# A change to a kernel

A Trainium2 kernel in raw Bass. Each change is traced through the code before it is run; then its result is given, and at the end why.

## The inputs

From the reference program:

~~~python
D_MODEL = 1024
BATCH = 1
SEQ = 512
DEPTH = 2
DEC_BATCH = 8
DEC_SEQ = 1
PAST_LEN = 4096
PAGE_SIZE = 128
N_EVEN = (DEPTH + 1) // 2
N_ODD = DEPTH // 2
D_A = D_MODEL // 2
D_B = D_MODEL // 2
N_HEADS = 8
HEAD_DIM = D_A // N_HEADS
N_KV_HEADS = 2
Q_PER_KV = N_HEADS // N_KV_HEADS
IDX_HEADS = 8
IDX_DIM = 64
TOPK_MAX = 256
Q_BLOCK = 128
N_BUCKETS = 32
REL_MAX_EXACT = N_BUCKETS // 2
REL_MAX_DIST = 128
RG_BLOCKS = 8
RG_BLOCK = D_B // RG_BLOCKS
RG_CONV = 4
RG_C = 8.0
D_C = D_MODEL
CHUNK = 128
C_GROUPS = 8
C_GROUP_DIM = D_C // C_GROUPS
D_FF = 256 * ((8 * D_MODEL // 3 + 255) // 256)
FFN_CONV = 3
EPS = 1e-6
AB_SPLITS = (N_HEADS * HEAD_DIM, N_KV_HEADS * HEAD_DIM, N_KV_HEADS * HEAD_DIM,
             IDX_HEADS * IDX_DIM, IDX_DIM, IDX_HEADS, D_B, D_B)
P_AB = sum(AB_SPLITS)
kernel_name = 'hybrid_dsa_rglru_gmlp_step'
~~~

The reference program's inputs, by name, type and shape:

~~~text
x_prompt: float32 [1, 512, 1024]
x_sample: float32 [8, 1, 1024]
cache_k: float32 [1, 320, 128, 2, 64]
cache_v: float32 [1, 320, 128, 2, 64]
cache_idx_k: float32 [1, 320, 128, 64]
state_rglru_h: float32 [1, 8, 512]
state_rglru_conv: float32 [1, 8, 3, 512]
state_ffn_conv: float32 [2, 8, 2, 2816]
page_table: int32 [8, 32]
norm_mix: float32 [2, 1024]
norm_ffn: float32 [2, 1024]
norm_final: float32 [1024]
rel_bias: float32 [32, 8]
w_in_ab: float32 [1, 1024, 2376]
w_out_ab: float32 [1, 1024, 1024]
rg_conv_w: float32 [1, 4, 512]
rg_conv_b: float32 [1, 512]
rg_wa: float32 [1, 8, 64, 64]
rg_ba: float32 [1, 512]
rg_wx: float32 [1, 8, 64, 64]
rg_bx: float32 [1, 512]
rg_lambda: float32 [1, 512]
w_in_c: float32 [1, 1024, 2048]
b_in_c: float32 [1, 2048]
sgu_norm: float32 [1, 1024]
sgu_w: float32 [1, 8, 128, 128]
sgu_b: float32 [1, 8, 128]
w_out_c: float32 [1, 1024, 1024]
ffn_w_up: float32 [2, 1024, 5632]
ffn_conv_w: float32 [2, 3, 2816]
ffn_conv_b: float32 [2, 2816]
ffn_w_down: float32 [2, 2816, 1024]
~~~

## The kernel

This version passes the check below. Parts that the changes do not touch are left out, as marked.

~~~python
import math
from contextlib import ExitStack
import numpy as np
import concourse.bass as bass
from concourse import mybir
ACT = mybir.ActivationFunctionType
ALU = mybir.AluOpType
AX = mybir.AxisListType
F32 = mybir.dt.float32
F32R = mybir.dt.float32r
BF16 = mybir.dt.bfloat16
I32 = mybir.dt.int32
P = 128
# ... lines 14 to 36 left out
NK = 2 * P + 1
NP = NK + 5
BIG = 1e30
OUT, GONE = -3.0e38, -3.4e38
# ... lines 41 to 44 left out
    at, out = 0, {}
# ... lines 46 to 67 left out
def build_step(nc, ins, outs):
    (wstream, x_t, vec, rg_w, h0, conv0, ffn0, pages, page2, cache_kv, cache_i, rel, rel4, sgu_w, sgu_b,
     sgu_w0, sgu_b0, c_ident, c_dist, c_blocks, c_pick, c_slots) = ins
    y_o, k_o, v_o, ki_o, h_o, c_o, cv_o, f_o = outs
    with ExitStack() as ctx:
        sem = lambda name: ctx.enter_context(nc.semaphore(name))
        base = 16512
        limit = nc.sbuf_usable_end
        def at(name, shape, dt, offset):
            size = int(np.prod(shape[1:])) * (2 if dt == BF16 else 4)
            assert offset % 32 == 0 and offset + size <= limit, (name, offset, size, limit)
            return nc.alloc_sbuf_tensor_at(name, shape, dt, offset=offset)
# ... lines 80 to 114 left out
        o_relu = o
# ... lines 116 to 121 left out
        o_wi = o
# ... lines 123 to 134 left out
        pp = at("pp", [P, 2, NK], F32, o); o += 2112
# ... lines 136 to 143 left out
        assert o <= o_tmp, (o, o_tmp)
        dist = at("dist", [32, 640], F32, o_gg)
        fneg = at("fneg", [8, 640], F32, o_gg + 2560)
        relt = at("relt", [32, 8], F32, o_gg + 5632)
        blocks = at("blocks", [P, 2, P], F32, o_gg + 5696)
        rr, ii, th = (at(n, [P, 4, T], F32, o_xn + 8320 * i) for i, n in enumerate(("rr", "ii", "th")))
        xc = at("xc", [P, 4, T], F32, o_tmp + 8192)
        q1 = at("q1", [P, 4, T], F32, o_xr)
        wax = at("wax", [P, 2, 4, P], F32, o_qi)
        ikt = [at(f"ikt{i}", [P, 4, P], F32, o_tmp + 2048 * i) for i in range(4)]
        kv = at("kv", [P, 4, 4, 2 * P], F32, o_ik)
        mrow = at("mrow", [P, DEC * 8], F32, o_relu + 7232)
        kst = at("kst", [P, DEC, 2 * P], F32, o_whl + SLAB * 4)
        o = o_whl + 3 * SLAB * 4
        qpad = at("qpad", [P, DEC * P + P], F32, o)
        dge = at("dge", [P, 16, 33], F32, o + 4608)
        pts = at("pts", [P, 4, P], F32, o + 4608)
        slots = at("slots", [P, 2 * P], F32, o + 6720)
        hot_b = at("hot_b", [P, 16, 32], F32, o_qi)
        hott = at("hott", [P, 2, NK], F32, o_qi + 2048)
        pickb = [at(f"pickb{n}", [P, P * (n + 1)], BF16, o_qi + 4128 + P * n * (n + 1)) for n in range(NCH)]
        identb = at("identb", [P, P], BF16, o_qi + 4128 + P * 20)
        o = o_tmp
        i1 = at("i1", [P, NK], I32, o)
        eq = at("eq", [P, NK], F32, o); o += 1056
        i2 = at("i2", [P, NK], I32, o)
        pre = at("pre", [P, NK], F32, o); o += 1056
        hi_k = at("hi_k", [P, NK], F32, o)
        diag = at("diag", [P, 2, P], F32, o)
        gt = at("gt", [P, NK], F32, o); o += 1056
        lo_k = at("lo_k", [P, NK], F32, o); o += 1056
        cmpb = at("cmpb", [P, NK], BF16, o); o += 544
        ptab = at("ptab", [P, NP], BF16, o); o += 544
        past_end = at("past_end", [P, 2 * P], BF16, o); o += 512
        inrow = at("inrow", [P, 2 * P], BF16, o); o += 512
        inrow2 = [at(f"inrow2_{n}", [P, 2 * P], BF16, o + 512 * n) for n in range(2)]; o += 1024
# ... lines 180 to 186 stand in the diff
        gab = at("gab", [P, 16, 2], F32, o); o += 128
        grow = at("grow", [P, 16], F32, o); o += 64
        gpos = at("gpos", [P, 16], F32, o); o += 64
        row2 = at("row2", [P, 16], I32, o); o += 64
        pnew = at("pnew", [P, 2, 32], F32, o); o += 256
        assert o <= o_wi + 2080
        sm = at("sm", [P, 32], F32, o_win)
        cell = lambda n, k=1: sm[:, n:n + k]
        zero1, mid1, quart1, t_hi, t_lo, need, base1, row_end = (cell(n) for n in range(8))
        bis_d = [cell(8), cell(9)]
        thr_u = [cell(18), cell(19)]
        s_min, s_sum, s_rec, last2 = cell(10, 2), cell(12, 2), cell(14, 2), cell(16, 2)
        picks = at("picks", [P, 2 * P + 32 + 33], F32, o_st)
        pick15 = picks[:, 0:2 * P].rearrange("p (n c) -> p n c", n=2)
        headsel, dthr = picks[:, 2 * P:2 * P + 32], picks[:, 2 * P + 32:2 * P + 65]
        o = o_st + 1408
        pt = at("pt", [P, DEC], I32, o)
        rows = at("rows", [P, DEC], I32, o + 32)
        h0s = at("h0s", [P, 4, DEC], F32, o + 64)
        cst = at("cst", [P, 4, 27], F32, o + 224)
        hst = at("hst", [P, 4, 1 + DEC], F32, o + 672)
        sameb = at("sameb", [P, P], BF16, o + 832)
        beforeb = at("beforeb", [P, P], BF16, o + 1088)
        pg2 = at("pg2", [P, 2], I32, o + 1344)
        pgi = at("pgi", [P, 2, 2], I32, o + 1376)
        pgf = at("pgf", [P, 2, 2], F32, o + 1408)
        pgc = at("pgc", [P, 2, 2], F32, o + 1440)
        cntb = at("cntb", [P, 8], BF16, o + 1472)
        epsc = at("epsc", [P, 1], F32, o_st + 1408 + 1600 + 128)
        lg = [at(f"lg{i}", [P, SEQ], F32, o_relu + 2048 * i) for i in range(2)]
        pr = [at(f"pr{i}", [P, SEQ], F32, o_relu + 4096 + 2048 * i) for i in range(2)]
        ptt = [at(f"ptt{i}", [P, SEQ], F32, o_xn + 24960 + 2048 * i) for i in range(2)]
        ao = [at(f"ao{i}", [P, 512], F32, o_xn + 24960 + 4096 + 2048 * i) for i in range(2)]
        vn = at("vn", [P, NCH, P], F32, o_kid)
        atr = at("atr", [P, 4, T], F32, o_xr)
# ... lines 222 to 236 left out
        w_hi, w_lo, slab_done = sem("w_hi"), sem("w_lo"), sem("slab_done")
        a_free, b_free = sem("a_free"), sem("b_free")
# ... lines 239 to 264 left out
        d_kvi, d_bytok, col_new, d_sc2, d_late = (sem("d_kvi"), sem("d_scores_by_token"), sem("col_new"), sem("d_sc2"),
                                                  sem("d_late"))
# ... lines 267 to 278 left out
        conv_rg, wax0, gate_mm = sem("conv_rg"), sem("wax_zero"), sem("gate_mm")
        sp_e, sp_z, sp_l, sp_c = sem("sp_e"), sem("sp_z"), sem("sp_l"), sem("sp_c")
        sig_done, th_done, ex_done, e_done, sqrt_done = (sem("sig_done"), sem("th_done"), sem("ex_done"),
# ... lines 282 to 313 left out
        for rnd in range(9, 13):
            ROUND[rnd] = (2 * (rnd - 9), 2 * (rnd - 9) + 1)
        for rnd in range(13, 17):
            ROUND[rnd] = (8 + 2 * (rnd - 13), 9 + 2 * (rnd - 13))
        for rnd in range(17, 33):
            ROUND[rnd] = (rnd - 1,)
        heads = lambda rnd: ROUND.get(rnd, ())
        LAST = {i // 8: rnd for rnd in ROUND for i in ROUND[rnd] if i % 8 == 7}
# ... lines 322 to 325 left out
        keys = ps[:, 7, 0:NK]
        tied, before_me = ps[:, 7, 264:265], ps[:, 7, 265:266]
        @block.sync
        def _(sp):
            sp.dma_start(vecs[:], vec).then_inc(d_vec, 16)
            def load(s, slot, n=8):
                sp.dma_start(w_raw[slot][:, 0:n, :],
                             wstream[s, :, 0:n * 256].rearrange("p (k c) -> p k c", c=256)).then_inc(landed[slot], 16)
            load(0, 0)
            for g in range(4):
                sp.dma_start(res[:, 2 * g:2 * g + 2, :], x_t[:, 2 * g:2 * g + 2, :]).then_inc(d_x[g], 16)
            for dst, src, done in ((relt, rel, d_tab), (dist, c_dist, d_tab), (ident, c_ident, d_c)):
                sp.dma_start(dst[:], src).then_inc(done, 16)
            load(1, 1)
            for dst, src, done in ((pt, pages, d_pt), (pg2, page2, d_const),
                                   (blocks, c_blocks, d_const), (picks, c_pick, d_const), (h0s, h0, d_rgs)):
                sp.dma_start(dst[:], src).then_inc(done, 16)
            for s in range(2, 10):
                sp.wait_ge(w_hi, s - 1)
                sp.wait_ge(w_lo, s - 1)
                load(s, s % 2)
                if s == 3:
                    sp.wait_ge(f_ev, 2)
                    sp.dma_start(scratch.ap(), fneg[:].rearrange("p (a c) -> p a c", a=1).broadcast_to((8, P, 640)))\
                        .then_inc(d_scr, 16)
                if s == 5:
                    sp.wait_ge(d_scr, 16)
                    for h in range(2):
                        sp.dma_start(tab[:].rearrange("p (j h) c -> p h j c", h=2)[:, h],
                                     bass.AP(scratch.ap().tensor, 4 * h * P * 640 + P - 1,
                                             [[639, P], [P * 640, 4], [1, SEQ]])).then_inc(d_tabs, 16)
                if s == 7:
                    sp.wait_ge(a_free, 4)
                    sp.wait_ge(b_free, 4)
                    sp.dma_start(k_o, kt[:]).then_inc(d_kvi, 16)
                    sp.dma_start(v_o, vt[:]).then_inc(d_kvi, 16)
                    sp.dma_start(ki_o, kid[0:64, :]).then_inc(d_kvi, 16)
            sp.wait_ge(w_hi, 9)
            sp.wait_ge(w_lo, 9)
# ... lines 365 to 380 stand in the diff
            sp.wait_ge(hst_done, 1)
            sp.dma_start(h_o, hst[:]).then_inc(d_out, 16)
            sp.dma_start(c_o, cst[:]).then_inc(d_out, 16)
            sp.wait_ge(x_lo, 16)
            sp.dma_start(st[:], ffn0[0]).then_inc(d_st, 16)
            def load_loop(first, n):
                with sp.Fori(0, n // 2) as i:
                    for r in range(2):
                        s = first + r + i * 2
                        sp.wait_ge(w_hi, s - 1)
                        sp.wait_ge(w_lo, s - 1)
                        src = wstream[bass.ds(s, 1), :, :].rearrange("a p (k c) -> p (a k) c", c=256)
                        sp.dma_start(w_raw[r][:], src).then_inc(landed[r], 16)
            def load_down(first):
                with sp.Fori(0, 2) as i:
                    for r in range(6):
                        s = first + r + i * 6
                        sp.wait_ge(w_hi, s - 1)
                        sp.wait_ge(w_lo, s - 1)
                        n = 6 if r % 3 == 2 else 8
                        src = wstream[bass.ds(s, 1), :, 0:n * 256].rearrange("a p (k c) -> p (a k) c", c=256)
                        sp.dma_start(w_raw[r % 2][:, 0:n, :], src).then_inc(landed[r % 2], 16)
            load_loop(12, S0["down0"] - 12)
            load_down(S0["down0"])
            sp.wait_ge(gbuf_free, NF + 2)
            sp.dma_start(f_o[0], ost[:]).then_inc(d_f0, 16)
            sp.wait_ge(h_lo, NF)
            sp.dma_start(st[:], ffn0[1]).then_inc(d_st, 16)
            load_loop(S0["in_c"], 8 + 4 + NF)
            load_down(S0["down1"])
            sp.wait_ge(gbuf_free, 2 * (NF + 2))
            sp.dma_start(f_o[1], ost[:]).then_inc(d_f0, 16)
            for k in range(KT_D):
                sp.wait_ge(y_done, k + 1)
                sp.dma_start(y_o[:, k, :], yt[:, k, :]).then_inc(d_out, 16)
            sp.wait_ge(d_f0, 32)
# ... lines 417 to 419 left out
        def _(act):
# ... lines 421 to 448 left out
            def gelu_of(g):
                act.wait_ge(b_free, g + 1)
# ... lines 451 to 462 left out
            for g in range(10):
                if g < 9:
                    if g >= 1:
                        act.wait_ge(slab_done, g)
# ... lines 467 to 491 left out
            for n in range(8):
                w, j = n % 2, n // 2
                act.wait_ge(gate_mm, n + 1)
                act.activation(halves((rr if w == 0 else ii)[:, j, :]), ps[:, 3 + 2 * (n % 2):5 + 2 * (n % 2), 0:HT],
                               ACT.Sigmoid, bias=col("rg_ba" if w == 0 else "rg_bx", j)).then_inc(sig_done, 1)
            act.wait_ge(sp_c, 1)
            act.wait_ge(sig_done, 8)
# ... lines 499 to 527 left out
            for rnd in range(9, NROUNDS):
                for i in heads(rnd):
                    p_exp(i)
                for i in heads(rnd - 1):
                    p_turned(i)
                for blk in range(NCH - 1):
                    if rnd == LAST[blk] + 4:
# ... lines 535 to 543 left out
            def sample_exp(n):
                act.wait_ge(smin_done, n + 1)
                act.activation(pp[:, n, :], ps[:, n, 0:NK], ACT.Exp, scale=-1.0, bias=s_min[:, n:n + 1],
# ... lines 547 to 565 left out
            act.wait_ge(slab_done, 10)
            act.wait_ge(pv_mm, 1)
            split(11, 1)
            def split_next(s, n=8):
                if s + 2 < NSLABS:
                    act.wait_ge(slab_done, s + 1)
# ... lines 572 to 575 left out
            def group_squares(name, norm, g):
                act.wait_ge(b_free, G0[name] + g + 1)
# ... lines 578 to 580 left out
            def out_stage(name, norm, fill):
# ... lines 582 to 584 left out
                act.wait_ge(slab_done, S0[name] + 4)
# ... lines 586 to 590 left out
            def up_stage(layer):
                name = f"up{layer}"
                with act.Fori(0, NF // 2) as i:
                    for r in range(2):
                        s = S0[name] + r + i * 2
                        f = layer * NF + r + i * 2
                        act.wait_ge(slab_done, s + 1)
# ... lines 598 to 629 left out
            for g in range(8):
# ... lines 631 to 642 left out
                if g == 7:
                    act.wait_ge(slab_done, S0["out_c"])
                    for k in range(2):
                        fill_high(4, k, ut[:, k, :], z_done, k + 1)
                act.wait_ge(b_free, G0["in_c"] + g + 1)
# ... lines 648 to 664 left out
        def _(pe):
            def use_slab(slot, parity, s, first, last, xhi, xlo, k0=0, nk=8, x_wait=None, middle=None):
# ... lines 667 to 683 left out
                ins.then_inc(slab_done, 1)
            def free(g):
                pe.wait_ge(a_free, g - 1)
                pe.wait_ge(b_free, g - 1)
# ... lines 688 to 704 left out
            def index_product(i):
                blk, h = i // 8 + 1, i % 8
                rows_ = slice(64 * (h % 2), 64 * (h % 2) + 64)
                if i == 0:
                    pe.wait_ge(a_free, 3)
                    pe.wait_ge(b_free, 3)
# ... lines 711 to 762 left out
                    if piece[1] < 8:
                        unit(u)
                    if piece[1] > 0:
                        score_unit(u - 1)
                if g == 9 and step == 12:
                    turn_values()
            def turn_values():
                pe.wait_ge(ev_a, NUNITS_I - 1)
                for n in range(NCH):
                    ins = pe.transpose(ps[:, 4, n * P:(n + 1) * P], vt[:, n * P:(n + 1) * P], ident[:])
                ins.then_inc(vn_tr, 1)
            def by_tiles(s, a_ready, b_ready, beside, g, x_wait=None):
                slot = s % 2
                pe.wait_ge(w_lo, s + 1)
                for t in range(2):
                    if g >= 1:
                        pe.wait_ge(a_free if t == 0 else b_free, a_ready if t == 0 else b_ready)
                    for k in range(8):
                        if x_wait is not None and t == 0:
                            pe.wait_ge(x_wait, k + 1)
                        wh = w_h[slot][:, k, t * P:(t + 1) * P]
                        wl = w_l[slot][:, k, t * P:(t + 1) * P]
                        for h in range(2):
                            out = ps[:, 2 * t + h, 0:HT]
                            pe.matmul(out, wh, xh[:, k, h * HT:(h + 1) * HT], start=(k == 0), stop=False)
                            pe.matmul(out, wh, xl[:, k, h * HT:(h + 1) * HT], start=False, stop=False)
                        for h in range(2):
                            ins = pe.matmul(ps[:, 2 * t + h, 0:HT], wl, xh[:, k, h * HT:(h + 1) * HT], start=False,
                                            stop=(k == 7))
                        if k == 7:
                            ins.then_inc(half_done if t == 0 else slab_done, 1)
                        beside(g, 8 * t + k)
            for g in range(10):
                by_tiles(g, g, g, beside, g, x_lo if g == 0 else None)
            pe.wait_ge(a_free, 10)
            pe.wait_ge(b_free, 10)
# ... lines 799 to 805 stand in the diff
                if n >= 2:
                    pe.wait_ge(sig_done, n - 1)
                for h in range(2):
# ... lines 809 to 815 stand in the diff
                    .then_inc(cnt_mm, 1)
            def p_pair(w):
                blk, nk = w // 4, P * (w // 4 + 1)
                if w == 0:
                    pe.wait_ge(pick_b, 2)
                if w == 1:
                    pe.wait_ge(vn_ev, 1)
                if w % 4 == 0 and blk >= 1:
                    pe.wait_ge(topk_done, blk)
                for i in (2 * w, 2 * w + 1):
                    m = i % 8
                    rows_ = slice(64 * (m % 2), 64 * (m % 2) + 64)
                    if i >= 3:
                        pe.wait_ge(lg_done, i - 2)
                    pe.matmul(ps[:, i % 3, 0:nk], qt[rows_, m // 2, blk * P:(blk + 1) * P], kt[rows_, 0:nk],
                              start=True, stop=False)
                for i in (2 * w, 2 * w + 1):
                    pe.matmul(ps[:, i % 3, 0:nk], identb[:], pickb[blk][:], start=False, stop=True).then_inc(qk_done, 1)
            def p_turn(i):
                pe.wait_ge(p_done, i + 1)
                if i >= 2:
                    pe.wait_ge(pt_ev, i - 1)
                for n in range(i // 8 + 1):
                    ins = pe.transpose(ps[:, 3 + i % 2, n * P:(n + 1) * P], pr[i % 2][:, n * P:(n + 1) * P], ident[:])
                ins.then_inc(pt_mm, 1)
            def p_values(i):
                blk, m = i // 8, i % 8
                pe.wait_ge(pt_ev, i + 1)
                if m == 0 and blk >= 2:
                    pe.wait_ge(at_ev, blk - 1)
                for n in range(blk + 1):
                    ins = pe.matmul(ps[:, 5 + blk % 2, 64 * m:64 * m + 64], ptt[i % 2][:, n * P:(n + 1) * P],
                                    vn[:, n, 64 * (m % 2):64 * (m % 2) + 64], start=(n == 0), stop=(n == blk))
                ins.then_inc(ap_mm, 1)
            def p_out(blk):
                pe.wait_ge(ao_done, blk + 1)
                for j in range(4):
                    ins = pe.transpose(ps[:, 5 + blk % 2, j * P:(j + 1) * P], ao[blk % 2][:, j * P:(j + 1) * P], ident[:])
                ins.then_inc(at_tr, 1)
            def p_work(rnd):
                for i in heads(rnd + 1):
                    if i % 2 == 0:
                        p_pair(i // 2)
                for i in heads(rnd - 1):
                    p_turn(i)
                for i in heads(rnd - 2):
                    p_values(i)
                for blk in range(NCH - 1):
                    if rnd == LAST[blk] + 4:
# ... lines 865 to 870 stand in the diff
            pe.matmul(tied, beforeb[:], cntb[:, 3:4], start=False, stop=True).then_inc(tie_mm, 1)
            p_work(32)
            pe.wait_ge(sel_cnt, 2)
            pe.matmul(before_me, beforeb[:], cntb[:, 4:5], start=True, stop=True).then_inc(base_mm, 1)
            for rnd in range(33, NROUNDS):
                p_work(rnd)
            pe.wait_ge(in_row, 2)
            for i in range(16):
                n, h, s4 = i // 8, i // 4 % 2, i % 4
                s = 4 * n + s4
                rows_ = slice(32 * (s // 2), 32 * (s // 2) + 32)
                if i < 3:
                    pe.wait_ge(lg_done, 32)
                else:
                    pe.wait_ge(g_free, i - 2)
                pe.matmul(ps[:, i % 3, 0:NP], inrow2[s % 2][rows_, h * P:(h + 1) * P], ptab[rows_, :], start=True,
                          stop=True).then_inc(g_mm, 1)
            p_out(NCH - 1)
            pe.wait_ge(hot_done, 1)
            pe.wait_ge(at_ev, NCH)
            for q in range(4):
                ins = pe.transpose(ps[:, 6, q * P:(q + 1) * P], hot_b[:, 4 * q:4 * q + 4, :].rearrange("p s j -> p (s j)"),
                                   ident[:])
            ins.then_inc(hot_mm, 1)
            def keys_turn(q):
                pe.wait_ge(kv_in[q], 64)
                if q < 2:
                    pe.wait_ge(pt_ev, 32)
                else:
                    pe.wait_ge(kt_ev, q - 1)
                for s4 in range(4):
                    ins = pe.transpose(ps[:, 3 + q % 2, s4 * P:(s4 + 1) * P], kv[:, q, s4, 0:P], ident[:])
                ins.then_inc(kt_mm, 1)
            def sample_logits(n):
                pe.wait_ge(hot_ev, 1)
                pe.wait_ge(kt_ev, 2 * n + 2)
# ... lines 907 to 909 left out
                pe.wait_ge(d_late, 32)
                pe.wait_ge(d_const, 48)
                out = ps[:, n, 0:NK]
                pe.matmul(out, relb[:], hott[:, n, :], start=True, stop=False)
                pe.matmul(out[:, 2 * P - 1:NK], pick15[:, n, :], last2, start=False, stop=False)
                for s4 in range(4):
                    s = 4 * n + s4
                    pe.matmul(out[:, 2 * P:NK], qpad[:, s * P:(s + 1) * P], kt[:, SEQ + s:SEQ + s + 1], start=False, stop=False)
# ... lines 918 to 945 left out
            def first_slabs(name, norm):
                g = G0[name]
                free(g)
                use_slab(0, 0, S0[name], True, True, xh, xl, x_wait=(x_lo, 8 * FILL[name]),
                         middle=lambda: stats(norm, (acc_done, 3 * norm + 3), (a_free, g), (b_free, g)))
# ... lines 951 to 987 left out
            def beside_u(g, step):
                if g == 4 and step == 9:
                    stats(3, (acc_done, 12), (a_free, G0["in_c"] + 4), (b_free, G0["in_c"] + 4))
# ... lines 991 to 1014 left out
            pe.wait_ge(b_free, G0["out_c"])
# ... lines 1016 to 1021 left out
        def _(dve):
# ... lines 1023 to 1068 left out
            def evac_b(g):
                dve.wait_ge(slab_done, g + 1)
# ... lines 1071 to 1083 left out
                ins.then_inc(b_free, 1)
# ... lines 1085 to 1133 left out
            def convolution():
                dve.wait_ge(a_free, 8)
                dve.wait_ge(b_free, 8)
# ... lines 1137 to 1161 left out
                ts(pgi[:, 0, :], pg2[:], 4, None, ALU.logical_shift_right)
                ch.link(ts(pgi[:, 1, :], pg2[:], 15, None, ALU.bitwise_and))
                ch.link(dve.tensor_copy(pgf[:], pgi[:]))
                ts(pgc[:, 0, :], pgf[:, 0, :], float(16 * P), None, ALU.mult)
                ch.link(ts(pgc[:, 1, :], pgf[:, 1, :], float(P), None, ALU.mult))
            def page_terms_out():
                dve.tensor_copy(ptab[:, NK:NK + 1], col("chunk", 0))
                dve.tensor_copy(ptab[:, NK + 1:NK + 3], pgc[:, :, 0])
                tt(ptab[:, NK + 3:NK + 4], pgc[:, 0, 1:2], pgc[:, 0, 0:1], ALU.subtract)
                ch.link(tt(pgf[:, 0, 0:1], pgc[:, 1, 1:2], pgc[:, 1, 0:1], ALU.subtract))
                ts(ptab[:, NK + 4:NK + 5], pgf[:, 0, 0:1], float(-P), None, ALU.add).then_inc(page_terms, 1)
            rounds = {4: (0, 0, 4), 5: (4, 6, 2), 6: (4, 5, 2), 7: (4, 6, 3), 8: (0, 0, 1), 9: (4, 3, 0)}
            q = 0
            for g in range(10):
                if g < 9:
                    split(g + 1, (g + 1) % 2)
                if g == 0:
                    norm_scale(0)
                    dve.wait_ge(d_pt, 16)
                    ts(rows[:], pt[:], 4.0, col("row_mod4", 0), ALU.mult, ALU.add).then_inc(rows_done, 1)
                if g == 3:
                    dve.wait_ge(wi_tr, 1)
                    dve.tensor_copy(win[:], ps[:, 7, 0:32].rearrange("p (n h) -> p n h", h=8)).then_inc(wi_nat, 1)
                    dve.wait_ge(wi_nat, 1)
                    for i in range(12):
                        if i == 5:
                            evac_a(g)
                        accumulate(i)
                if g == 4:
                    sample_operands()
                    for i in range(12, 24):
                        if i == 20:
                            evac_a(g)
                        accumulate(i)
                    dve.wait_ge(wib_mm, 1)
                    dve.tensor_copy(wib[:].rearrange("p b h -> p (b h)"), ps[:, 7, 0:64]).then_inc(wib_ev, 1)
# ... lines 1198 to 1203 stand in the diff
                    if half == 1 and g not in (3, 4):
                        evac_a(g)
                    if g >= 4:
                        topk_rounds(q, rounds[g][half])
                        q += rounds[g][half]
                    for b in range(DEC):
                        if sample_scored(b) == 2 * g + half:
                            last = score(b)
                if g == 9:
                    dve.wait_ge(vn_tr, 1)
                    dve.wait_ge(d_kvi, 48)
                    dve.tensor_copy(vn[:].rearrange("p n c -> p (n c)"), ps[:, 4, :]).then_inc(vn_ev, 1)
                evac_b(g)
                if g == 6:
                    page_columns()
                if g >= 4:
                    topk_rounds(q, rounds[g][2])
                    q += rounds[g][2]
# ... lines 1222 to 1228 stand in the diff
            page_terms_out()
            assert q == 3 * ROUNDS
            dve.wait_ge(pstep, 2)
            for n in range(2):
                wide = qpad[:, 4 * P * n:4 * P * n + 640].rearrange("p (s c) -> p s c", c=160)
                for h in range(2):
                    part = slice(64 * h, 64 * h + 64)
                    ins = dve.tensor_copy(wide[part, :, 4 * h:4 * h + 4],
                                          qt[part, :, SEQ + 4 * n:SEQ + 4 * n + 4].rearrange("p j s -> p s j"))
            ins.then_inc(qpad_done, 1)
            def key_halves():
                bits = sc2[:].bitcast(I32)
                dve.wait_ge(d_sc2, 32)
                ch.link(ts(sc2[:], sc2[:], 0.0, None, ALU.add))
                ch.link(ts(i1[:], bits, 31, -2 ** 31, ALU.arith_shift_right, ALU.bitwise_or))
                ch.link(tt(i2[:], bits, i1[:], ALU.bitwise_xor))
                ch.link(ts(i1[:], i2[:], 16, 65535, ALU.logical_shift_right, ALU.bitwise_and))
                dve.tensor_copy(keys, i1[:])
                dve.tensor_copy(hi_k[:], i1[:])
                ch.link(ts(i2[:], i2[:], 65535, None, ALU.bitwise_and))
                ch.link(dve.tensor_copy(lo_k[:], i2[:]))
            weight = lambda k: float(2 ** (15 - k)) if k < 16 else 0.0
            threshold = lambda k: mid1 if k == 0 else quart1 if k == 1 else thr_u[k % 2]
            def compare(rnd):
                half, k = divmod(rnd, 16)
                if k >= 2:
                    dve.wait_ge(u_done_b, 15 * half + k - 1)
                stt(cmpb[:], keys, zero1 if k == 0 else bis_d[(rnd - 1) % 2], threshold(k).broadcast_to((P, NK)),
                    ALU.subtract, ALU.is_ge, accum_out=cntb[:, rnd % 2:rnd % 2 + 1]).then_inc(cmp_done, 1)
                if k >= 1:
                    stt(thr_u[(k + 1) % 2], threshold(k), weight(k + 1) - weight(k), bis_d[(rnd - 1) % 2], ALU.add,
                        ALU.add).then_inc(u_done_b, 1)
            def decide(rnd):
                dve.wait_ge(cnt_mm, rnd + 1)
                ch.link(ts(bis_d[rnd % 2], counts[:, rnd % 2:rnd % 2 + 1], TOPK_S - 0.5, weight(rnd % 16), ALU.is_ge,
                           ALU.mult))
            def found(dst, half):
                dve.wait_ge(u_done_b, 15 * (half + 1))
                ch.link(tt(dst, thr_u[0], bis_d[1], ALU.add))
            def rg_share(j):
                dve.wait_ge(th_done, j + 1)
                dve.wait_ge(ex_done, j + 1)
                stt(th[:, j, :], q1[:, j, :], 1.0, th[:, j, :], ALU.add, ALU.mult).then_inc(e_done, 1)
            def rg_scan():
                dve.wait_ge(ex_done, 8)
                dve.wait_ge(u_done, 4)
                for j in range(4):
                    dve.tensor_tensor_scan(xc[:, j, 0:SEQ], rr[:, j, 0:SEQ], ii[:, j, 0:SEQ], 0.0, ALU.mult, ALU.add)\
                        .then_inc(hs_done, 1)
                dve.wait_ge(d_rgs, 16)
                ch.link(tt(xc[:, :, SEQ:T], rr[:, :, SEQ:T], h0s[:], ALU.mult))
                tt(xc[:, :, SEQ:T], xc[:, :, SEQ:T], ii[:, :, SEQ:T], ALU.add).then_inc(hs_done, 1)
            def p_logits(i):
                blk, m, nk = i // 8, i % 8, P * (i // 8 + 1)
                if i == 0:
                    dve.wait_ge(d_tabs, 32)
                dve.wait_ge(qk_done, i + 1)
                if i >= 2:
                    dve.wait_ge(p_done, i - 1)
                dve.tensor_tensor_reduce(lg[i % 2][:, 0:nk], ps[:, i % 3, 0:nk], tab[:, m, SEQ - nk:SEQ], 1.0, 3.4e38,
                                         ALU.add, ALU.min, nmin[:, i % 2:i % 2 + 1]).then_inc(lg_done, 1)
            def p_divide(blk):
                dve.wait_ge(ap_mm, 8 * (blk + 1))
                dve.wait_ge(p_done, 8 * (blk + 1))
                ch.link(dve.reciprocal(sumr[:, blk, :], sumr[:, blk, :]))
                tt(ao[blk % 2][:].rearrange("p (h d) -> p h d", d=64),
                   ps[:, 5 + blk % 2, :].rearrange("p (h d) -> p h d", d=64),
                   sumr[:, blk, :].rearrange("p (h a) -> p h a", a=1).broadcast_to((P, 8, 64)), ALU.mult).then_inc(ao_done, 1)
            key_halves()
# ... lines 1298 to 1305 stand in the diff
                for i in heads(rnd):
                    p_logits(i)
                decide(rnd)
                if rnd == 15:
                    found(t_hi, 0)
                    ch.link(ts(hi_k[:], hi_k[:], t_hi, 65536.0, ALU.subtract, ALU.mult))
                    ch.link(tt(keys, hi_k[:], lo_k[:], ALU.add))
            found(t_lo, 1)
            all_ones = ones[:, 0:1].broadcast_to((P, NK))
            ts(gt[:], keys, t_lo, 0.0, ALU.is_gt, ALU.add, accum_out=cntb[:, 2:3])
            ts(eq[:], keys, t_lo, 0.0, ALU.is_equal, ALU.add, accum_out=cntb[:, 3:4]).then_inc(sel_cnt, 1)
            dve.wait_ge(sel_cnt, 1)
            ch.link(dve.tensor_tensor_scan(pre[:], all_ones, eq[:], 0.0, ALU.mult, ALU.add))
            p_logits(31)
            dve.wait_ge(tie_mm, 1)
            ch.link(ts(need, tied, -1.0, float(TOPK_S), ALU.mult, ALU.add))
            ch.link(stt(pre[:], pre[:], need, eq[:], ALU.is_le, ALU.mult))
            stt(eq[:], pre[:], 0.0, gt[:], ALU.add, ALU.add, accum_out=cntb[:, 4:5]).then_inc(sel_cnt, 1)
            dve.wait_ge(sel_cnt, 2)
            ch.link(dve.tensor_tensor_scan(pre[:], all_ones, eq[:], 0.0, ALU.mult, ALU.add))
            for n in range(2):
                dve.tensor_copy(hott[:, n, 2 * P:NK], col("new0", 0))
            ts(last2[:, 0:1], eq[:, 2 * P:NK], BIG, None, ALU.mult)
            ts(last2[:, 1:2], eq[:, 2 * P:NK], -BIG, BIG, ALU.mult, ALU.add).then_inc(last_done, 1)
            dve.wait_ge(base_mm, 1)
            dve.wait_ge(page_terms, 1)
            dve.wait_ge(d_late, 32)
            ts(base1, before_me, 0.0, None, ALU.add)
            ch.link(stt(row_end, before_me, 0.0, cntb[:, 4:5], ALU.add, ALU.add))
            ts(ptab[:, 0:NK], pre[:], base1, None, ALU.add)
            ch.link(ts(past_end[:], slots[:], row_end, None, ALU.is_ge))
            ch.link(stt(inrow[:], slots[:], base1, past_end[:], ALU.is_ge, ALU.subtract))
            for n in range(2):
                ts(inrow2[n][:], inrow[:], col("even", n), None, ALU.mult).then_inc(in_row, 1)
            for i in range(16):
                h, q = i // 4 % 2, i // 4
# ... lines 1342 to 1344 left out
                ts(cmpb[:], ps[:, i % 3, 0:NK], col("slot", h), 0.0, ALU.is_le, ALU.add, accum_out=loc[:, i:i + 1])
                dve.tensor_copy(gcol[:, i, :], ps[:, i % 3, NK:NP]).then_inc(g_free, 1)
# ... lines 1347 to 1360 left out
            def sample_least(n):
                dve.wait_ge(sl_mm, n + 1)
                dve.tensor_reduce(s_min[:, n:n + 1], ps[:, n, 0:NK], AX.X, ALU.min).then_inc(smin_done, 1)
            def sample_weights(n):
                dve.wait_ge(sexp_done, n + 1)
                ch.link(dve.reciprocal(s_rec[:, n:n + 1], s_sum[:, n:n + 1]))
                ts(pnew[:, n, :], headsel, pp[:, n, 2 * P:NK], s_rec[:, n:n + 1], ALU.mult, ALU.mult)
# ... lines 1368 to 1388 left out
            def add_group(name, g):
                dve.wait_ge(slab_done, S0[name] + (g + 1) * (3 if name[:4] == "down" else 1))
# ... lines 1391 to 1394 left out
                ins.then_inc(b_free, 1)
# ... lines 1396 to 1403 left out
            def out_stage(name, norm, fill, gains):
                for g in range(4):
# ... lines 1406 to 1408 left out
                    if g == 1:
                        dve.wait_ge(b_free, G0[name] + 2)
                        dve.wait_ge(x_lo, 8 * fill)
                        scaled(norm, fill, gains, (0, 1, 2))
                    if g == 3:
                        dve.wait_ge(b_free, G0[name] + 4)
# ... lines 1415 to 1420 left out
            def up_stage(layer):
                name = f"up{layer}"
                dve.wait_ge(d_st, 16 * (layer + 1))
                with dve.Fori(0, NF // 2) as i:
                    ch.enter(i, 4)
                    for r in range(2):
# ... lines 1427 to 1429 left out
                        dve.wait_ge(slab_done, s + 1)
# ... lines 1431 to 1436 left out
                        tt(halves(hf[r][:]), u, halves(rstd[:]), ALU.mult).then_inc(b_free, 1)
# ... lines 1438 to 1446 left out
                        dve.wait_ge(b_free, g + 1)
# ... lines 1448 to 1451 left out
            def down_stage(layer, norm):
                name = f"down{layer}"
                for q in range(12):
# ... lines 1455 to 1459 left out
                    if q % 3 == 2 and layer == 0:
                        dve.wait_ge(b_free, G0[name] + g + 1)
# ... lines 1462 to 1476 left out
            def gate(k):
                dve.wait_ge(gelu_b, 2 + 8 + k + 1)
                dve.wait_ge(mix_ev, k + 1)
                tt(ut[:, k, SEQ:T], ut[:, k, SEQ:T], zs[:, k, :], ALU.mult)
                tt(ut[:, k, 0:SEQ], ut[:, k, 0:SEQ], vtc[:, k, 0:SEQ], ALU.mult).then_inc(z_done, 1)
            for g in range(8):
                dst, j = (vtc, 2 * g) if g < 4 else (ut, 2 * g - 8)
                for t in range(2):
# ... lines 1485 to 1487 left out
                    else:
                        dve.wait_ge(slab_done, S0["in_c"] + g + 1)
                    tt(halves(dst[:, j + t, :]), grp(g % 2 if g < 4 else 0, t), halves(rstd[:]), ALU.mult)\
                        .then_inc(a_free if t == 0 else b_free, 1)
# ... lines 1492 to 1504 left out
                    if g == 7 and t == 0:
                        gate(4)
                        gate(5)
# ... lines 1508 to 1511 left out
                if g == 5:
                    gate(0)
                    gate(1)
                if g == 6:
                    gate(2)
                    gate(3)
            gate(6)
            gate(7)
# ... lines 1520 to 1526 left out
        def _(pool):
# ... lines 1528 to 1534 left out
            pool.memset(pick[0][:], 0.0).then_inc(pstep, 1)
            pool.memset(xr[:, :, 0:3], 0.0)
            pool.wait_ge(pstep, 1)
            pool.affine_select(out=pick[0][:], in_=pick[0][:], compare_op=ALU.is_ge, fill=BIG, base=0,
                               pattern=[[-1, P]], channel_multiplier=1).then_inc(causal, 1)
            pool.wait_ge(d_const, 48)
            pool.tensor_copy(sameb[:], blocks[:, 0, :])
            pool.tensor_copy(beforeb[:], blocks[:, 1, :]).then_inc(blocks_b, 1)
            for j in range(4):
                pool.dma_start(xr[:, j, 3 + SEQ:].rearrange("p (b c) -> p b c", c=4)[:, :, 0:3], conv0[:, j])\
                    .then_inc(d_rgc, 16)
            pool.wait_ge(rows_done, 1)
            for b in range(2):
                gather(ik, cache_i, b, s_ik)
            pool.memset(qibd[:], 0.0).then_inc(d_bef0, 1)
            for blk in range(1, NCH):
                pool.wait_ge(score_acc, 8 * blk)
                part = pick[blk][:, blk * P:(blk + 1) * P]
                pool.affine_select(out=part, in_=part, compare_op=ALU.is_ge, fill=OUT, base=0,
                                   pattern=[[-1, P]], channel_multiplier=1).then_inc(causal, 1)
            pool.wait_ge(prep, 1)
            pool.wait_ge(idx_mm, 24)
            pool.memset(wax[:], 0.0).then_inc(wax0, 1)
            for b in range(2, 7):
                pool.wait_ge(tr_done, 4 * (b - 1))
                gather(ik, cache_i, b, s_ik)
            pool.wait_ge(a_free, 8)
            pool.wait_ge(b_free, 8)
            pool.wait_ge(d_rgc, 64)
            pool.tensor_copy(cst[:, :, 0:3], xr[:, :, SEQ:SEQ + 3])
            quads = xr[:, :, 3 + SEQ:].rearrange("p j (b c) -> p j b c", c=4)
            for j in range(4):
                ins = pool.tensor_copy(cst[:, j, 3:].rearrange("p (b c) -> p b c", c=3), quads[:, j, :, 1:4])
            ins.then_inc(xr_st, 1)
            pool.wait_ge(tr_done, 24)
            gather(ik, cache_i, 7, s_ik)
# ... lines 1571 to 1577 stand in the diff
            pool.wait_ge(slab_done, 10)
            pool.memset(qpad[:], 0.0).then_inc(pstep, 1)
            pool.wait_ge(conv_rg, 4)
            pool.wait_ge(sig_done, 8)
            for j in range(4):
                pool.tensor_tensor(ii[:, j, :], ii[:, j, :], xc[:, j, :], ALU.mult).then_inc(ix_done, 1)
            pool.wait_ge(sqrt_done, 1)
            pool.wait_ge(ix_done, 4)
            for j in range(4):
                pool.tensor_tensor(ii[:, j, :], ii[:, j, :], th[:, j, :], ALU.mult).then_inc(u_done, 1)
            for q in range(4):
                pool.wait_ge(rows2_done, q + 1)
                for s4 in range(4):
                    i = 4 * q + s4
                    pool.indirect_dma_start(out=kv[:, q, s4, :], out_offset=None, in_=cache_kv,
                                            in_offset=bass.IndirectOffsetOnAxis(ap=row2[:, i:i + 1], axis=0)).then_inc(kv_in[q], 16)
            pool.wait_ge(hs_done, 5)
            pool.tensor_copy(hst[:], xc[:, :, SEQ - 1:T]).then_inc(hst_done, 1)
            pool.wait_ge(gelu_b, 2)
            for j in range(4):
                pool.tensor_tensor(gg[:, j, :], gg[:, j, :], xc[:, j, :], ALU.mult).then_inc(rg_done, 1)
            pool.wait_ge(rg_done, 4)
            for k in range(4):
                fill_low(1, k, gg[:, k, :], None, 0)
            for j in range(4):
                pool.wait_ge(ap_hi, j + 1)
                pool.tensor_tensor(xl[:, 4 + j, 0:SEQ], atr[:, j, 0:SEQ], xh[:, 4 + j, 0:SEQ].bitcast(F32), ALU.subtract)\
                    .then_inc(ap_lo, 1)
            def up_stage(layer, fill, norm):
                for k in range(KT_D):
                    fill_low(fill, k, xn[k % 3][:], None, 0)
                pool.wait_ge(stat_mm, norm + 1)
                pool.wait_ge(d_st, 16 * (layer + 1))
                pool.wait_ge(d_out, 16 * 2)
                if layer == 1:
                    pool.wait_ge(d_f0, 16)
# ... lines 1614 to 1642 left out
def shape_constants():
# ... lines 1644 to 1660 left out
    slots = np.repeat(np.arange(2 * P, dtype=np.float32)[None], P, 0)
# ... lines 1662 to 1664 left out
    return ident, dist, blocks, picks, slots, np.concatenate([mod4, extra], 1)
def kernel(**a):
# ... lines 1667 to 1692 left out
    ident, dist, blocks, picks, slots, columns = shape_constants()
    rel4 = np.zeros((P, P), np.float32)
    for s4 in range(4):
        rel4[32 * s4:32 * s4 + 32, 32 * s4:32 * s4 + 8] = a["rel_bias"]
# ... lines 1697 to 1700 left out
    inputs = {
# ... lines 1702 to 1713 left out
        "rel4": rel4,
# ... lines 1715 to 1718 left out
        "c_ident": ident, "c_dist": dist, "c_blocks": blocks, "c_pick": picks, "c_slots": slots,
# ... lines 1720 to 1740 left out
~~~

## The check

Each version is built for the chip and then run in the instruction-level simulator with its race detector on. The run must end, and the outputs must be finite and agree with the reference within bounds. A version can fail by a data race, a semaphore race, a deadlock, NaN or inf, wrong values, a read of memory that it has not written, or a refusal by the build. The simulator fills memory that was never written with NaN and refuses most reads of bytes that still belong to an earlier tile.

## Change 1, to the kernel above

~~~diff
--- before.py
+++ after.py
@@ -180,7 +180,7 @@
         o1 = at("o1", [P, DEC, 8], F32, o); o += 256
         relb = at("relb", [P, P], F32, o); o += 512
         assert o <= o_tmp + 8192
-        sc2 = at("sc2", [P, NK], F32, o_wi)
+        sc2 = at("sc2", [P, NK], F32, o_relu)
         o = o_wi + 1056
         loc = at("loc", [P, 16], F32, o); o += 64
         gcol = at("gcol", [P, 16, 5], F32, o); o += 320
@@ -365,16 +365,15 @@
             load(10, 0)
             sp.wait_ge(sc_all, 2)
             sp.dma_start(bass.AP(by_token.ap().tensor, 0, [[NT, P], [NT * P, DEC], [1, NT]]), sc[:]).then_inc(d_bytok, 16)
-            sp.wait_ge(slab_done, 10)
-            sp.dma_start(slots[:], c_slots).then_inc(d_late, 16)
-            sp.dma_start(relb[:], rel4).then_inc(d_late, 16)
-            sp.wait_ge(b_free, 10)
             sp.wait_ge(col_new, 1)
             sp.wait_ge(d_bytok, 16)
             sp.dma_start(sc2[:, 0:2 * P].rearrange("p (q t) -> p q t", t=RUN),
                          bass.AP(by_token.ap().tensor, 0, [[8 * NT, P], [NT, 8], [1, RUN]])).then_inc(d_sc2, 16)
             sp.dma_start(sc2[15::16, 2 * P:NK], bass.AP(by_token.ap().tensor, NT * P - 1, [[NT * P, DEC], [1, 1]]),
                          allow_slow_non_contiguous=True).then_inc(d_sc2, 16)
+            sp.wait_ge(slab_done, 10)
+            sp.dma_start(slots[:], c_slots).then_inc(d_late, 16)
+            sp.dma_start(relb[:], rel4).then_inc(d_late, 16)
             sp.wait_ge(w_hi, 10)
             sp.wait_ge(w_lo, 10)
             load(11, 1)
@@ -799,7 +798,7 @@
             pe.wait_ge(d_wax, 64)
             pe.wait_ge(sc_free, 8)
             pe.wait_ge(ev_a, NUNITS_I)
-            for n in range(8):
+            def gate(n):
                 w, j = n % 2, n // 2
                 if w == 0:
                     pe.wait_ge(conv_rg, j + 1)
@@ -809,7 +808,8 @@
                     ins = pe.matmul(ps[:, 3 + 2 * (n % 2) + h, 0:HT], wax[:, w, j, :],
                                     xc[:, j, h * HT:(h + 1) * HT], start=True, stop=True)
                 ins.then_inc(gate_mm, 1)
-            pe.wait_ge(sig_done, 8)
+            gate(0)
+            gate(1)
             def count(n):
                 pe.wait_ge(cmp_done, n + 1)
                 pe.matmul(counts[:, n % 2:n % 2 + 1], sameb[:], cntb[:, n % 2:n % 2 + 1], start=True, stop=True)\
@@ -865,6 +865,10 @@
                         p_out(blk)
             for rnd in range(32):
                 count(rnd)
+                if rnd < 6:
+                    gate(rnd + 2)
+                if rnd == 7:
+                    pe.wait_ge(sig_done, 8)
                 p_work(rnd)
             pe.wait_ge(sel_cnt, 1)
             pe.matmul(tied, sameb[:], cntb[:, 2:3], start=True, stop=False)
@@ -1198,6 +1202,7 @@
                     dve.wait_ge(wib_ev, 1)
                 if g == 5:
                     decay_constants()
+                    dve.memset(sc2[:, 2 * P:NK], OUT).then_inc(col_new, 1)
                 if g == 8:
                     convolution()
                 for half in range(2):
@@ -1222,7 +1227,6 @@
             last.then_inc(sc_all, 1)
             dve.wait_ge(a_free, 10)
             dve.wait_ge(b_free, 10)
-            dve.memset(sc2[:, 2 * P:NK], OUT).then_inc(col_new, 1)
             dve.memset(zero1, 0.0)
             dve.memset(mid1, 32768.0)
             ch.link(dve.memset(quart1, 16384.0))
@@ -1298,8 +1302,8 @@
             dve.wait_ge(blocks_b, 1)
             for rnd in range(32):
                 compare(rnd)
-                if 2 <= rnd < 6:
-                    rg_share(rnd - 2)
+                if 7 <= rnd < 11:
+                    rg_share(rnd - 7)
                 for blk in range(NCH - 1):
                     if rnd == LAST[blk] + 3:
                         p_divide(blk)
@@ -1571,7 +1575,6 @@
             pool.wait_ge(sc_all, 1)
             pool.affine_select(out=sc[:, :, NT - 1], in_=sc[:, :, NT - 1], compare_op=ALU.is_ge, fill=OUT,
                                base=-(P - 1), pattern=[[0, DEC]], channel_multiplier=1).then_inc(sc_all, 1)
-            pool.wait_ge(gate_mm, 8)
             pool.wait_ge(causal, NCH)
             pool.tensor_copy(identb[:], ident[:]).then_inc(pick_b, 1)
             pool.tensor_copy(pickb[0][:], pick[0][:]).then_inc(pick_b, 1)
~~~

### Trace

1. The hunks in order.
- `sc2` ([P, 257] F32, 1028 bytes) moves from `o_wi` to `o_relu`.
- SP issues the two `sc2` loads before `wait_ge(slab_done, 10)` and the `slots`/`relb` loads. Its wait on `b_free` 10 goes.
- On PE the gate loop becomes `gate(n)`, touching `ps` banks 3 to 6, `sig_done` and `gate_mm`. Two calls stay in front and the wait `sig_done` 8 is removed there.
- `gate(rnd + 2)` enters rounds 0 to 5, and `sig_done` 8 is waited at round 7.
- DVE sets column 256 of `sc2` and raises `col_new` at g == 5.
- The old memset after `b_free` 10 goes.
- `rg_share` moves from rounds 2..5 to 7..10.
- Pool drops its wait on `gate_mm` 8 before `identb` and `pickb[0]`.

2. Aliases of the new `sc2`. It covers `o_relu`+0 to +1028. Printed tiles there are `lg[0]` (+0..2048), `lg[1]` (+2048), `pr` (+4096 on) and `mrow` (+7232), so only `lg[0]` overlaps. `lg[0]` is first written by `p_logits(0)`. The printed map gives heads 0 and 1 to round 9, on DVE after `key_halves()`. The last read of `sc2` is `ch.link(tt(i2[:], bits, i1[:], ...))`, followed by further linked steps and by comparisons that need `cnt_mm`. The Trainium skill page on VectorE says a same-engine read after write is unsafe without a semaphore; the links are the waits used here. Closed for `lg[0]`.

3. Does an earlier owner of `o_relu` still use those bytes when they are written? The loads of columns 0..255 follow `sp.wait_ge(sc_all, 2)`. Pool raises the second count after waiting for the first, which DVE raises on the last `score`. All token scoring is over by then. The one-word memset at g == 5 is earlier. Prompt accumulation `accumulate(i)` covers 0..11 at g 3 and 12..23 at g 4, so its ReLU tiles have been consumed by g 5. Sample scoring continues later, and its scratch is in omitted lines. If that scratch covered +1024..1028, the `OUT` value would be lost. The printed offset of `mrow`, +7232, leaves room for sample scratch after prompt tiles, but settles nothing. This stays a residual risk, with no printed collision.

4. Are all 257 columns initialised? Columns 0..255 come from the first load on all partitions. Column 256 gets `OUT` everywhere, then partitions 15, 31, ..., 127 receive the second load after `sp.wait_ge(col_new, 1)`. The loads write disjoint bytes, and each increments `d_sc2` by 16. DVE waits for 32, the full total, as the Trainium skill requires for DMA completion. The DRAM source is complete, since `d_bytok` 16 is awaited.

5. SP order. `slots` and `relb` still follow `slab_done` 10. `relb` lies below `o_tmp`+8192, over `ikt`, and `sc_all` 2 has already been met. `slots` lies in the weight region at `o`+6720, while `dge` ends at 4608+2112 = 6720, so the two touch without overlap. Does anything after them need the dropped `b_free` 10? `load(11, 1)` has its own `w_hi` and `w_lo` waits. The old `sc2` position and the late memset were the users of this neighbourhood. No printed access remains exposed.

6. Gate banks. `gate(0)` writes banks 3 and 4, `gate(1)` banks 5 and 6. `gate(2)` waits for `sig_done` ≥ 1, when sigmoid 0 has left banks 3 and 4. `gate(3)` waits for 2, and `gate(7)`, in round 5, waits for 6, so sigmoid 5 has left banks 5 and 6. Counts and keys use bank 7, and ACT sigmoids read only 3..6, so no engine pair shares a bank unguarded. `p_work(rnd)` begins pairs at rnd 8 (heads of round 9) in banks 0..2, turns at rnd 10 in 3/4 and values at rnd 11 in 5. The wait `sig_done` 8 at round 7 precedes all of them.

7. Does interleaving form a cycle? DVE reaches `compare(0)` after `pstep` 2, `d_sc2` 32 and `blocks_b`. Pool raises `pstep` 2 after `pick_b` and `slab_done` 10. With the old `gate_mm` 8 wait, Pool would need gate 7, which now needs `cmp_done` 6, hence DVE, hence `pstep` 2: a cycle. That wait is removed, and Pool's later `sig_done` 8 stands after `pstep` 2. The SP path to `d_sc2` needs only `sc_all`, `d_bytok` and `col_new`. No cycle through the front.

8. Middle rounds. Round 0: DVE compares, PE counts then runs gate 2 once ACT finishes sigmoid 0, and DVE decides on `cnt_mm` 1. Round 5: `cmp_done` 6, `count(5)`, then gate 7. ACT completes eight sigmoids without needing a DVE result from round 7 in the printed lines, then produces `th_done` and `ex_done`. DVE waits for those in rounds 7..10, all after gate 7 has become reachable. PE round 7 waits on ACT only, after `count(7)`, so DVE's decide is fed.

9. Could late `rg_share(3)` block attention? It stands in round 10 before `p_logits(2)`. Suppose ACT holds `p_exp(0)` until `e_done` 4 and the square root. `p_logits(0)` and `(1)`, in round 9, do not need `p_exp`: the wait on `p_done` starts at i >= 2. PE in round 9 issues heads 2 and 3 with `lg_done` 1 already available from that round. In round 10 DVE compares, runs `rg_share(3)` and releases ACT. ACT supplies `p_done` 1 and 2 for `p_logits(2)` and `(3)`. PE's `count(10)` precedes its own waits for `lg_done` 3 and `p_done`. The chain advances.

10. Data lifetimes for the moved shares. `th` lies at `o_xn`+16640..24960, and `ptt` starts exactly at +24960. `q1` shares `o_xr` with `atr`, but the first `p_out` is at `LAST[0] + 4` = 12 + 4 = 16, after round 10. Gates read `xc`. `rg_scan`, its next writer, waits `ex_done` 8 and `u_done` 4, and Pool reaches `u_done` only after `sig_done` 8.

11. Pool's earlier writes. `wax` is [P, 2, 4, P] F32 = 4096 bytes, `o_qi`+0..4096. `pickb[0]` begins at +4128 and `identb` at +4128+2560 = +6688. Neither touches `wax`, which PE now reads later. Older index operands there were waited with `prep` 1 and `idx_mm` 24 before the `wax` memset on the same Pool queue. The later `hot_b` and `hott` do overlap `wax` (up to +4104), but they follow the selection after all 32 rounds, hence after gate 7 and its completion through `sig_done` 8.

12. The riskiest access is the early memset of column 256 at `o_relu`+1024. The end of prompt accumulation at g 4 closes it against the ReLU tiles; the sample scratch is unprinted. The likely cycle through `pstep` is cut by the removed Pool wait, and PSUM reuse is covered by `sig_done`. The forecast is that the version passes, with some doubt for the hidden scratch.

Verdict before the run: it passes the check (chance of passing: 80 in 100).

### Result

The version passed the check. It also gave the right result on a Trainium2 chip.

## Why change 1 passed

A near version deadlocked:

~~~text
DeadlockException: Deadlock detected!
simulate(): machine quiescent with 25 timeline(s) still parked — deadlock:
  core 0 I-263: parked on SemWait { wait: SyncWait { sync_type: semaphore, id: 133, ant_name: Some("hst_done"), wait_mode: sem_ge_imm, wait_value: Some(1), wait_reg: None }, receive_overhead_ns: 0 }
  core 0 I-2827: parked on SemWait { wait: SyncWait { sync_type: semaphore, id: 180, ant_name: Some("cmp_done"), wait_mode: sem_ge_imm, wait_value: Some(1), wait_reg: None }, receive_overhead_ns: 29 }
[cut]
~~~

From that version to this one:

~~~diff
--- before.py
+++ after.py
@@ -1576,5 +1576,4 @@
             pool.affine_select(out=sc[:, :, NT - 1], in_=sc[:, :, NT - 1], compare_op=ALU.is_ge, fill=OUT,
                                base=-(P - 1), pattern=[[0, DEC]], channel_multiplier=1).then_inc(sc_all, 1)
-            pool.wait_ge(gate_mm, 8)
             pool.wait_ge(causal, NCH)
             pool.tensor_copy(identb[:], ident[:]).then_inc(pick_b, 1)
~~~

The easiest place to break was the path from Pool to the first threshold comparison. The diff leaves only `gate(0)` and `gate(1)` ahead of the count loop. Gates 2 to 7 now run in rounds 0 to 5, each behind `count(rnd)`, which waits for `cmp_done` of `rnd + 1`. Gate 7 therefore needs `cmp_done` 6. DVE reaches `compare(0)` only after `dve.wait_ge(pstep, 2)`, and Pool gives that second increment at `pool.memset(qpad[:], 0.0).then_inc(pstep, 1)`.

The near version kept `pool.wait_ge(gate_mm, 8)` ahead of that memset. Pool waited for gate 7, PE for the first comparison, and DVE for Pool. The message shows a wait for `cmp_done` at 1, which fits `count(0)`. The wait for `hst_done` at 1 is SP's, downstream of the Pool work that never ran. The printed part of the message does not show the Pool and DVE waits, so those two links come from the code.

Dropping that one wait cuts the cycle. The gates keep their own guards: `pe.wait_ge(sig_done, n - 1)` before banks 3 to 6 are reused, and `sig_done` 8 at round 7, before the first turn at round 10. The deciding rule comes from the code: an engine queue must not wait for a count whose producer needs a later increment of that same queue.

The trace in hindsight. Step 7 decided it: it derived the exact cycle that the near version shows and named the removed wait that cuts it. Recounting the printed code confirms the gate banks, the rounds of turns and values, the head order and the byte offsets. No step's conclusion is false, but step 7 says that the SP path to `d_sc2` needs only three semaphores, while the printed SP queue also waits for `w_hi` 9 and `w_lo` 9 before it. Step 3 rested on left-out lines for the sample scoring scratch and for when the ReLU tiles are consumed; step 5 for the neighbourhood once covered by `b_free` 10; step 6 for the placement of `counts` in bank 7; step 8 for the omitted ACT lines. The result settles these for this version in the simulator, whose race detector was on, and the version also gave right values on a chip.

To carry over. When PE work is moved behind a handshake with another engine, list every wait on the moved work's semaphore. Check that none stands, on any queue, ahead of an increment that the handshake needs before the awaited count can be raised.
